# A change to a kernel

A Trainium2 kernel in raw Bass. Each change is traced through the code before it is run; then its result is given, and at the end why.

## The inputs

From the reference program:

~~~python
D_MODEL = 1024
BATCH = 1
SEQ = 1024
DEPTH = 1
DEC_BATCH = 1
DEC_SEQ = 64
PAST_LEN = 2048
CHUNK = 64
D_MIX = D_MODEL
POOL_WIDTH = D_MIX // 2
POOL_WINDOWS = (2, 4, 8, 16)
N_POOL_GROUPS = len(POOL_WINDOWS)
POOL_GROUP_W = POOL_WIDTH // N_POOL_GROUPS
POOL_HIST = max(POOL_WINDOWS) - 1
HEAD_DIM = 64
N_HEADS = (D_MIX - POOL_WIDTH) // HEAD_DIM
N_KV_HEADS = 2
GQ = N_HEADS // N_KV_HEADS
ATTN_WIDTH = N_HEADS * HEAD_DIM
KV_WIDTH = N_KV_HEADS * HEAD_DIM
IN_WIDTH = POOL_WIDTH + ATTN_WIDTH + 2 * KV_WIDTH
WINDOW = 128
PREV_CHUNKS = WINDOW // CHUNK
N_EXPERTS = 64
TOP_K = 6
N_EXPERT_GROUPS = 8
TOPK_GROUPS = 4
D_EXPERT = 256
D_SHARED = 256
ROUTED_SCALE = 2.5
EXPERT_BLOCK = 128
NORM_EPS = 1e-6
kernel_name = 'streaming_pool_swa_sink_moe'
_drawn_inputs = setup_inputs
def setup_inputs(seed: int = 0) -> dict:
    key = jax.random.key(seed)
    ks = jax.random.split(key, 24)
    def nrm(k, shape, scale):
        return jax.random.normal(k, shape, jnp.float32) * scale
    kv_rows = min(WINDOW, PAST_LEN)
    return {
        'x_prompt': nrm(ks[0], (BATCH, SEQ, D_MODEL), 1.0),
        'x_sample': nrm(ks[1], (DEC_BATCH, DEC_SEQ, D_MODEL), 1.0),
        'c_prompt': nrm(ks[2], (BATCH, D_MODEL), 1.0),
        'c_sample': nrm(ks[3], (DEC_BATCH, D_MODEL), 1.0),
        'state_pool': nrm(ks[4], (DEPTH, DEC_BATCH, POOL_HIST, POOL_WIDTH), 1.0),
        'cache_k': nrm(ks[5], (DEPTH, DEC_BATCH, kv_rows, N_KV_HEADS, HEAD_DIM), 1.0),
        'cache_v': nrm(ks[6], (DEPTH, DEC_BATCH, kv_rows, N_KV_HEADS, HEAD_DIM), 1.0),
        'w_ada': nrm(ks[7], (DEPTH, D_MODEL, 6 * D_MODEL), 0.5 * D_MODEL ** -0.5),
        'b_ada': nrm(ks[8], (DEPTH, 6 * D_MODEL), 0.02),
        'norm_gains': 1.0 + nrm(ks[9], (DEPTH, 4, D_MODEL), 0.05),
        'w_in': nrm(ks[10], (DEPTH, D_MODEL, IN_WIDTH), D_MODEL ** -0.5),
        'w_pool': nrm(ks[11], (DEPTH, N_POOL_GROUPS, POOL_GROUP_W, POOL_GROUP_W), POOL_GROUP_W ** -0.5),
        'pool_scale': 1.0 + nrm(ks[12], (DEPTH, POOL_WIDTH), 0.05),
        'attn_sinks': nrm(ks[13], (DEPTH, N_HEADS), 0.5),
        'w_out': nrm(ks[14], (DEPTH, D_MIX, D_MODEL), D_MIX ** -0.5),
        'w_router': nrm(ks[15], (DEPTH, D_MODEL, N_EXPERTS), D_MODEL ** -0.5),
        'router_bias': nrm(ks[16], (DEPTH, N_EXPERTS), 0.01),
        'w_gate': nrm(ks[17], (DEPTH, N_EXPERTS, D_MODEL, D_EXPERT), D_MODEL ** -0.5),
        'w_up': nrm(ks[18], (DEPTH, N_EXPERTS, D_MODEL, D_EXPERT), D_MODEL ** -0.5),
        'w_down': nrm(ks[19], (DEPTH, N_EXPERTS, D_EXPERT, D_MODEL), D_EXPERT ** -0.5),
        'ws_gate': nrm(ks[20], (DEPTH, D_MODEL, D_SHARED), D_MODEL ** -0.5),
        'ws_up': nrm(ks[21], (DEPTH, D_MODEL, D_SHARED), D_MODEL ** -0.5),
        'ws_down': nrm(ks[22], (DEPTH, D_SHARED, D_MODEL), D_SHARED ** -0.5),
    }
def setup_inputs(seed=0):
    import zlib
    import numpy as np
    out = dict(_drawn_inputs(seed))
    spreads = {}
    factors = {'attn_sinks': 8.0}
    for name, (base, spread) in spreads.items():
        noise = np.random.default_rng([zlib.crc32(name.encode()), seed]).standard_normal(out[name].shape)
        drawn = base * np.exp(spread * noise) if base else spread * noise
        out[name] = __import__('jax').numpy.asarray(drawn.astype(out[name].dtype))
    for name, factor in factors.items():
        out[name] = (out[name] * factor).astype(out[name].dtype)
    return out
~~~

## The kernel

This version passes the check below. Parts that the changes do not touch are left out, as marked.

~~~python
from contextlib import ExitStack
import concourse.bass as bass
from concourse import mybir
F32 = mybir.dt.float32
F32R = mybir.dt.float32r
BF16 = mybir.dt.bfloat16
I32 = mybir.dt.int32
U32 = mybir.dt.uint32
ALU = mybir.AluOpType
ACT = mybir.ActivationFunctionType
AX = mybir.AxisListType
P = 128
D = 1024
KD = D // P
SEQ, DEC = 1024, 64
N = SEQ + DEC
NT = -(-N // P)
ROWS = [min(P, N - P * t) for t in range(NT)]
# ... lines 19 to 22 left out
HIST = max(WINDOWS) - 1
HD = 64
# ... lines 25 to 28 left out
NE, TOPK, EG, TOPG = 64, 6, 8, 4
DE = 256
KF = DE // P
SCALE_R = 2.5
# ... lines 33 to 40 stand in the diff
PIECES = 4
WSLOT = KD * 2 * DE + KF * D
UL = HIST + SEQ + HIST + DEC
# ... lines 44 to 47 left out
for _c in range(2, SEQ // CHUNK):
    CHUNKS.append((64 * _c, 64 * (_c - 2), 192, "odd" if _c % 2 else "v", (_c - 2) // 2))
CHUNKS.append((SEQ, SEQ, 192, "v", SEQ // P))
def build(nc, x_prompt, x_sample, c_prompt, c_sample, state_pool, cache_k, cache_v, w_ada, b_ada,
# ... lines 52 to 54 left out
    with ExitStack() as ctx:
        def sb(name, shape, dt=F32):
            return ctx.enter_context(nc.sbuf_tensor(name, shape, dt))
        def sem(name):
            return ctx.enter_context(nc.semaphore(name))
        h2_rows = nc.dram_tensor("h2_rows", (N, D), F32, kind="Internal").ap()
        x1_rows = nc.dram_tensor("x1_rows", (N, D), F32, kind="Internal").ap()
        y_acc = nc.dram_tensor("y_acc", (N + P, D), F32, kind="Internal").ap()
        BIG, TR, XS, RW = RING * WSLOT, KD * N, NT * D, 4 * 2 * D
        arena = sb("arena", [P, BIG + TR + XS + RW])
        big = arena[:, 0:BIG]
        tr = arena[:, BIG:BIG + TR]
        xs = arena[:, BIG + TR:BIG + TR + XS]
        rowsb = arena[:, BIG + TR + XS:BIG + TR + XS + RW].rearrange("p (a c n) -> p a c n", a=4, c=2)
        def f32r_at(name, where, n):
            return nc.alloc_sbuf_tensor_at(name, [P, n], F32R, offset=SBUF_AT + 4 * where)
        lor = f32r_at("lo_ring", 0, BIG)
        hi_gu = f32r_at("hi_gate_up", BIG + TR, (HIS - 1) * WSLOT + 2 * KD * DE)
        hi_dn = f32r_at("hi_down", BIG + TR + 2 * KD * DE, (HIS - 1) * WSLOT + KF * D)
        MAT = KD * DE
        raw = [nc.alloc_sbuf_tensor_at(f"raw{m}", [P, (RING - 1) * WSLOT + MAT], F32, offset=SBUF_AT + 4 * MAT * m)
               for m in range(3)]
        assert WSLOT == 3 * MAT
        colv = sb("colv", [P, 100])
        sil = sb("sil", [P, KD, 2])
        mods = sb("mods", [P, 2 * KD, 2])
        a1 = sb("a1", [P, KD, 2])
        ident = sb("ident", [P, P])
        ones = sb("ones", [P, P])
        onesb = sb("onesb", [P, P], BF16)
        triub = sb("triub", [P, P], BF16)
        iota1 = sb("iota1", [P, P])
        base = sb("base", [P, TAB])
        padcol = sb("padcol", [P, 1])
        prow = sb("prow", [P, 1])
        iotae = sb("iotae", [P, NE])
        lower8 = sb("lower8", [P, EG, EG])
        rec = sb("rec", [P, 16])
        ss = sb("ss", [P, NT])
        rstd = sb("rstd", [P, NT])
        ss1 = sb("ss1", [P, NT])
        r1 = sb("r1", [P, NT])
        ss2 = sb("ss2", [P, NT])
        r2 = sb("r2", [P, NT])
        ss3 = sb("ss3", [P, NT])
        r3 = sb("r3", [P, NT])
        sink = sb("sink", [P, NJ])
        wrt = sb("wrt", [P, KD, NE])
# ... lines 103 to 111 stand in the diff
        lasti = sb("lasti", [1, NE], I32)
# ... lines 113 to 127 stand in the diff
               (at(0, KD * 512), at(WSLOT + KD * INW, KD * 512), at(WSLOT + KD * INW + KD * 512, KD * 512),
                tr_at(0, KD * 512))]
        q = at(0, NJ * N).rearrange("p (j n) -> p j n", j=NJ)
        kT = at(NJ * N, KL)
# ... lines 132 to 139 left out
        assert sF + 4 * D <= 3 * WSLOT and vat + 10 * KV <= 3 * WSLOT and NJ * N + KL <= WSLOT
        u = at(3 * WSLOT, NG * UL).rearrange("p (g n) -> p g n", g=NG)
        vodd = at(3 * WSLOT + NG * UL, 8 * KV).rearrange("p (t n) -> p t n", n=KV)
        assert NG * UL + 8 * KV <= WSLOT
        wpool = at(vat + 10 * KV, NG * P).rearrange("p (g n) -> p g n", g=NG)
        assert vat + 10 * KV + NG * P <= 3 * WSLOT
        at_g = [2 * WSLOT]
        Xh, Xl = f32r_tiles("Xh", sF + 2 * D, KD), f32r_tiles("Xl", sF + 3 * D, KD)
        aTsh, aTsl = f32r_tiles("aTsh", BIG + TR + WSLOT, KF), f32r_tiles("aTsl", BIG + TR + WSLOT + DE, KF)
        def g_buf(n):
            at_g[0] += n
            assert at_g[0] <= sF + 2 * D
            return at(at_g[0] - n, n)
        shy = [g_buf(D), g_buf(D)]
        sgs, ups, acts = g_buf(DE), g_buf(DE), g_buf(DE)
        actTs = g_buf(KF * P).rearrange("p (k n) -> p k n", k=KF)
# ... lines 156 to 161 left out
        assert WSLOT + 3 * D <= XS
# ... lines 163 to 166 left out
        def s_buf(n):
            at_s[0] += n
            assert at_s[0] <= NT * D
# ... lines 170 to 209 left out
        def pair(b):
            return ps[:, b:b + 2, :].rearrange("p b n -> p (b n)")
# ... lines 212 to 242 left out
        uz_s = sem("uz_s")
# ... lines 244 to 305 left out
        lo_gu = sem("lo_gu")
        lo_d = sem("lo_d")
        oh_s = sem("oh_s")
        slot_mm = sem("slot_mm")
        idx_s = sem("idx_s")
        gathered = sem("gathered")
        xt_mm = sem("xt_mm")
        xt_s = sem("xt_s")
        xtl_s = sem("xtl_s")
        gu_mm = sem("gu_mm")
        silu_s = sem("silu_s")
# ... lines 317 to 320 left out
        slot_col = sem("slot_col")
        dn_mm = sem("dn_mm")
        yw_s = sem("yw_s")
        added = sem("added")
# ... lines 325 to 330 left out
        def chained(eng, s):
            n = [0]
            def link(ins):
                n[0] += 1
                ins.then_inc(s, 1)
                eng.wait_ge(s, n[0])
# ... lines 337 to 361 left out
        def evac_group(eng, n, kind, c, a, n_):
            src = bank(n % 4)
            def copy(out, in_):
                return eng.activation(out, in_, ACT.Copy)
# ... lines 366 to 369 left out
            if kind == "pool":
                out, sc = hT[:, c, a:a + n_], colv[:, 96 + c:97 + c]
                return eng.activation(out, src[:, 0:n_], ACT.Copy, scale=sc)
# ... lines 373 to 380 left out
        def raw_of(e, m):
            return raw[m][:, bass.ds((e & (RING - 1)) * WSLOT, MAT)]
        def lo_of(e, m, n=1):
            return lor[:, bass.ds((e & (RING - 1)) * WSLOT + m * MAT, n * MAT)]
        def hi_of(e, m, n=1):
            if m == 2:
                return hi_dn[:, bass.ds((e & (HIS - 1)) * WSLOT, MAT)]
            return hi_gu[:, bass.ds((e & (HIS - 1)) * WSLOT + m * MAT, n * MAT)]
        def split_rest(eng, e, m):
            return eng.tensor_tensor(lo_of(e, m), raw_of(e, m), hi_of(e, m).bitcast(F32), ALU.subtract)
# ... lines 391 to 394 left out
        def sh_lo(m):
            return lor[:, 3 * WSLOT + m * MAT:3 * WSLOT + (m + 1) * MAT]
# ... lines 397 to 409 stand in the diff
            sp.dma_start(stg[0:48, :], b_ada[0].rearrange("(r n) -> r n", n=P)).then_inc(small_in, 16)
            sp.dma_start(stg[48:80, :], norm_gains[0].rearrange("g (r n) -> (g r) n", n=P)).then_inc(small_in, 16)
# ... lines 412 to 416 left out
            for t in range(6):
                sp.dma_start(xb[t][0:ROWS[t], :], rows_of(x_prompt, x_sample, t)).then_inc(x_in[t], 16)
# ... lines 419 to 422 left out
            for t in range(6, NT):
                sp.wait_ge(ht_mm, t - 5)
                sp.dma_start(xb[t - 6][0:ROWS[t], :], rows_of(x_prompt, x_sample, t)).then_inc(x_in[t], 16)
# ... lines 426 to 448 left out
            def load_gate_up(g, s):
                for m, v in enumerate((gate_v, up_v)):
                    src = v.rearrange("(g s) p n -> s g p n", s=RING)[s, bass.ds(g, 1)].rearrange("a p n -> (a p) n")
                    sp.dma_start(raw_at(m, s), src).then_inc(gu_slot[s], 16)
            def load_down(g, s):
                src = down_v.rearrange("(g s) p k n -> s g p k n", s=RING)[s, bass.ds(g, 1)].rearrange("a p k n -> (a p) k n")
                sp.dma_start(raw_at(2, s).rearrange("p (k n) -> p k n", k=KF), src).then_inc(dn_slot[s], 16)
# ... lines 456 to 460 left out
            for t in range(3):
                sp.dma_start(xf(t)[0:ROWS[t], :], rows_of(x_prompt, x_sample, t)).then_inc(x_in[t], 16)
            sp.dma_start(raw_at(0, 3), ws_gate[0].rearrange("(p k) n -> p (k n)", k=KD)).then_inc(wsh_s, 16)
            sp.dma_start(raw_at(1, 3), ws_up[0].rearrange("(p k) n -> p (k n)", k=KD)).then_inc(wsh_s, 16)
            sp.dma_start(raw_at(2, 3).rearrange("p (k n) -> p k n", k=KF), ws_down[0].rearrange("(k p) n -> p k n", p=P)).then_inc(wsh_s, 16)
            load_expert(0, 0)
            for t in range(NT):
                sp.wait_ge(x1_s, t + 1)
                sp.dma_start(x1_rows[P * t:P * t + ROWS[t], :], xf(t)[0:ROWS[t], :]).then_inc(x1_st[t % 3], 16)
                if 1 <= t < NT - 2:
# ... lines 471 to 473 left out
                    sp.dma_start(xf(u_)[0:ROWS[u_], :], rows_of(x_prompt, x_sample, u_)).then_inc(x_in[u_], 16)
                sp.wait_ge(h2_s, t + 1)
                sp.dma_start(h2_rows[P * t:P * t + ROWS[t], :], h2p[t % 2][0:ROWS[t], :]).then_inc(h2_st[t % 2], 16)
# ... lines 477 to 482 left out
            for t in range(NT):
                sp.wait_ge(shy_s, t + 1)
                sp.dma_start(y_acc[P * t:P * t + ROWS[t], :], shy[t % 2][0:ROWS[t], :]).then_inc(shy_st[t % 2], 16)
# ... lines 486 to 498 left out
            with sp.Fori(1, NE // RING) as g:
                for s in range(RING):
                    last_of = sp.value_load(lasti[0:1, :].rearrange("a (g s) -> a s g", s=RING)[:, s, bass.ds(g - 1, 1)],
                                            min_val=0, max_val=MAX_TILES - 1)
# ... lines 503 to 515 left out
            for t in range(NT):
                if D * t % WSLOT == 0:
                    e = NE - RING + D * t // WSLOT
                    last_of = sp.value_load(lasti[0:1, e:e + 1], min_val=e, max_val=MAX_TILES - 1)
# ... lines 520 to 526 stand in the diff
                sp.wait_ge(fin_s[t % 2], t // 2 + 1)
                sp.dma_start(rows_of(y_prompt, y_sample, t), x1_t(t)[0:ROWS[t], :]).then_inc(stored, 16)
            sp.wait_ge(stored, 16 * (2 + NT))
            sp.wait_ge(pool_st, 32)
        @block.gpsimd
        def _(pool):
# ... lines 533 to 535 left out
            pool.dma_start(rbias[:, :], router_bias[0:1, :].to_broadcast([P, NE])).then_inc(misc_in, 16)
            pool.dma_start(wrt[:, :, :].rearrange("p k n -> p (k n)"), w_router[0].rearrange("(p k) n -> p (k n)", k=KD)).then_inc(misc_in, 16)
            pool.dma_start(stin[:, :], state_pool[0, 0]).then_inc(misc_in, 16)
# ... lines 539 to 545 stand in the diff
            pool.memset(ones[:, :], 1.0)
            pool.memset(onesb[:, :], 1.0)
            link(pool.memset(triub[:, :], 1.0))
# ... lines 549 to 552 left out
            pool.iota(base[:, :], [[P, TAB]], base=0, channel_multiplier=0, **low)
            pool.iota(padcol[:, :], [[0, 1]], base=N + 1, channel_multiplier=1, **low)
# ... lines 555 to 560 left out
            pool.memset(wtab[:, :], 0.0).then_inc(const_pool, 1)
            pool.wait_ge(const_pool, 2)
            pool.wait_ge(ada_mm, 4)
            pool.memset(u[:, :, 0:HIST], 0.0).then_inc(uz_s, 1)
# ... lines 565 to 567 left out
            ins.then_inc(uz_s, 1)
            pool.wait_ge(uz_s, 2)
# ... lines 570 to 577 left out
            for t in range(NT):
# ... lines 579 to 581 left out
                pool.tensor_tensor(xf(t)[r, :], xf(t)[r, :], tmpf[r, :], ALU.add).then_inc(x1_s, 1)
# ... lines 583 to 586 left out
                pool.tensor_tensor(h2p[t % 2][r, :].rearrange("p (k q) -> p q k", k=KD),
                                   junkf[r, :].rearrange("p (q k) -> p q k", k=KD),
                                   rowsb[r, 2, c, :].rearrange("p (q k) -> p q k", k=KD), ALU.add).then_inc(h2_s, 1)
# ... lines 590 to 611 left out
                if t + 1 < NT:
                    sh_x(t + 1)
# ... lines 614 to 657 stand in the diff
                pool.tensor_tensor(x1_t(t)[r, :], x1_t(t)[r, :], y_t(t)[r, :], ALU.add).then_inc(fin_s[0], 1)
        @block.scalar
        def _(act):
# ... lines 661 to 665 left out
            for g in range(3):
                three = range(3 * g, 3 * g + 3)
                for t in three:
                    r = slice(0, ROWS[t])
                    act.wait_ge(x_in[t], 16)
                    ins = act.activation(pair(4)[r, :], xb[t % 6][r, :], ACT.Square, accum_out=ss[r, t:t + 1])
# ... lines 672 to 678 left out
                for t in three:
                    r = slice(0, ROWS[t])
                    act.activation(xb[t % 6][r, :], xb[t % 6][r, :], ACT.Copy, scale=rstd[r, t:t + 1]).then_inc(xn_s, 1)
                if g == 0:
                    for b in range(4):
                        act.wait_ge(ada_mm, b + 1)
                        act.activation(mrow[:, 512 * b:512 * (b + 1)], bank(b)[0:2, :], ACT.Copy).then_inc(mrow_s, 1)
            for n, (kind, c, a, n_) in enumerate(groups):
                act.wait_ge(proj_mm, n + 1)
                evac_group(act, n, kind, c, a, n_).then_inc(ev_s, 1)
                if n == N_PROJ - 1:
                    act.wait_ge(outs_mm, 2)
                    act.wait_ge(row_s, 8)
                    act.activation(outst_p[:, 0, :], bank(4)[0:HIST, :], ACT.Copy)
                    act.activation(outst_p[:, 1, :], bank(5)[0:HIST, :], ACT.Copy)
                    act.activation(outst_k[:, 0, :], bank(6)[:, 0:KV], ACT.Copy)
                    act.activation(outst_k[0:DEC, 1, :], bank(6)[0:DEC, KV:2 * KV], ACT.Copy).then_inc(outs_ev, 1)
# ... lines 696 to 700 left out
            def exps(n):
# ... lines 702 to 706 left out
                for j in range(NJ):
                    src = ps[:, 2 * (n % 2) + j // 2, 192 * (j % 2):192 * (j % 2) + nk]
                    ins = act.activation(probs[b][:, j, 0:nk], src, ACT.Exp, bias=small[:, b, 1, j:j + 1],
                                         scale=HD ** -0.5, accum_out=small[:, b, 4, j:j + 1])
                ins.then_inc(ex_s, 1)
            def copy_pta(n):
# ... lines 713 to 716 left out
                if nk >= 128:
                    act.activation(pta[n % 2], bank(4).rearrange("p (j n) -> p j n", j=NJ), ACT.Copy).then_inc(pta_s, 1)
# ... lines 719 to 725 left out
            def h2t_copy(t):
                act.wait_ge(h2t_mm, t + 1)
                act.activation(hT[:, :, P * t:P * t + ROWS[t]],
                               pair(4).rearrange("p (k n) -> p k n", k=KD)[:, :, 0:ROWS[t]], ACT.Copy).then_inc(h2t_s, 1)
            for t in range(NT):
# ... lines 731 to 734 left out
                act.activation(junkf[r, :], pair(2 * (t % 2))[r, :], ACT.Square, accum_out=ss1[r, t:t + 1]).then_inc(ssm_s, 1)
                if t >= 1:
                    h2t_copy(t - 1)
                if 3 <= t < 6:
                    act.wait_ge(wsh_s, 48)
                    act.activation(sh_hi(t - 3), sh_raw(t - 3), ACT.Copy).then_inc(wsh_hi, 1)
# ... lines 741 to 751 left out
            def round_x(t):
# ... lines 753 to 756 left out
                act.activation(Xh[:, :, r], hT[:, :, P * t:P * t + ROWS[t]], ACT.Copy).then_inc(xh_s, 1)
            def sh_silu(t):
# ... lines 759 to 762 left out
                act.activation(sgs[r, :], bank(4)[r, 0:DE], ACT.Silu).then_inc(shs_s, 1)
                act.activation(ups[r, :], bank(4)[r, DE:2 * DE], ACT.Copy).then_inc(shs_s, 1)
            def sh_tail(t):
# ... lines 766 to 769 left out
                act.activation(shy[t % 2][r, :], pair(0)[r, :], ACT.Copy).then_inc(shy_s, 1)
            def at_copy(t):
                r = slice(0, ROWS[t])
                act.wait_ge(sht_mm, t + 1)
                src = bank(5)[:, 0:DE].rearrange("p (k n) -> p k n", k=KF)[:, :, r]
                act.activation(actTs[:, :, r], src, ACT.Copy)
                act.activation(aTsh[:, :, r], src, ACT.Copy).then_inc(ath_s, 1)
# ... lines 777 to 791 left out
            def round_gate_up(e):
                act.wait_ge(gu_ready, e + 1)
                for m in range(2):
                    act.activation(hi_of(e, m), raw_of(e, m), ACT.Copy).then_inc(round_gu, 1)
            def round_down(e):
                act.wait_ge(dn_ready, e + 1)
                act.activation(hi_of(e, 2), raw_of(e, 2), ACT.Copy).then_inc(round_d, 1)
            def xt_copy(i):
                act.wait_ge(xt_mm, i + 1)
                act.activation(xTh, pair(0).rearrange("p (k n) -> p k n", k=KD), ACT.Copy).then_inc(xt_s, 1)
            def silu_of(i):
                act.wait_ge(gu_mm, i + 1)
                act.activation(sg, bank(4)[:, 0:DE], ACT.Silu).then_inc(silu_s, 1)
# ... lines 805 to 814 stand in the diff
            xt_copy(0)
            round_gate_up(1)
            round_down(0)
# ... lines 818 to 824 stand in the diff
                with act.If(f > 1):
                    round_gate_up(e + 1)
                act.wait_ge(gu_mm, i + 1)
                act.wait_ge(act_s, i)
                act.activation(sg, bank(4)[:, 0:DE], ACT.Silu).then_inc(silu_s, 1)
# ... lines 830 to 839 stand in the diff
                    act.wait_ge(y_in[t], 32)
                    ins = act.activation(pair(4)[r, :], y_t(t)[r, :], ACT.Square, accum_out=ss3[r, t:t + 1])
# ... lines 842 to 848 left out
        def _(dve):
# ... lines 850 to 858 left out
            def mean_eps(s):
                return dve.tensor_scalar(s, s, 1.0 / D, EPS, ALU.mult, ALU.add)
# ... lines 861 to 868 left out
            link(dve.tensor_tensor(mods[:, :, :], bank(6)[:, 0:4 * KD].rearrange("p (r c) -> p r c", c=2),
                                   colv[:, 0:2 * KD].unsqueeze(2).to_broadcast([P, 2 * KD, 2]), ALU.add))
            dve.scalar_tensor_tensor(a1[:, :, :], mods[:, KD:2 * KD, :], 1.0,
                                     colv[:, 48:48 + KD].unsqueeze(2).to_broadcast([P, KD, 2]), ALU.add, ALU.mult)\
# ... lines 873 to 888 left out
            def pooling():
                dve.wait_ge(ev_s, N_U)
                dve.wait_ge(outs_mm, 1)
                dve.wait_ge(uz_s, 1)
                for g, w in enumerate(WINDOWS):
# ... lines 894 to 898 left out
                    first = slice(HIST, HIST + w - 1)
# ... lines 900 to 903 left out
                    dve.tensor_copy(u[:, g, first], fix[:, 0:w - 1]).then_inc(pooled, 1)
                    dve.wait_ge(pooled, g + 1)
            for i, (_, kind, gain_row) in enumerate(VECS):
                for k in range(KD):
                    m = KD * i + k
                    dve.wait_ge(piece_in[m % PIECES], 16 * (m // PIECES + 1))
                    for c in range(2):
                        if k == 0:
                            dve.tensor_scalar(acc[c], piece[m % PIECES], sil[:, k, c:c + 1], None, ALU.mult).then_inc(acc_s, 1)
                        else:
                            dve.wait_ge(acc_s, 2 * m + c - 1)
                            dve.scalar_tensor_tensor(acc[c], piece[m % PIECES], sil[:, k, c:c + 1], acc[c],
                                                     ALU.mult, ALU.add).then_inc(acc_s, 1)
                dve.wait_ge(bg_in, 16 * sum(1 + (g is not None) for _, _, g in VECS[:i + 1]))
                dve.wait_ge(row_mm, i + 1)
                for c in range(2):
                    row = rowsb[:, kind, c, :]
                    link(dve.tensor_tensor(row, pair(6 if c == 0 else 4), brow, ALU.add))
                    if kind == 1:
                        dve.scalar_tensor_tensor(row, row, 1.0, grow, ALU.add, ALU.mult).then_inc(row_s, 1)
# ... lines 924 to 928 left out
            def maxima(n):
# ... lines 930 to 938 left out
                dve.tensor_tensor(v[:, 2, :], sink[:, :], v[:, 1, :], ALU.add).then_inc(mx_s, 1)
# ... lines 940 to 1039 left out
            link(dve.tensor_scalar(wp[:, :, :, 1], mask, 0.0, prow[:, 0:1], ALU.mult, ALU.add))
# ... lines 1041 to 1043 left out
            for j in range(1, NT):
                link(dve.scalar_tensor_tensor(ntl[:, :], cnt[:, :], float(P * j), ntl[:, :], ALU.is_gt, ALU.add))
            link(dve.tensor_tensor_scan(tend[:, :], ones[:, 0:NE], ntl[:, :], 0.0, ALU.mult, ALU.add))
            link(dve.tensor_tensor(tst[:, :], tend[:, :], ntl[:, :], ALU.subtract))
            link(dve.tensor_scalar(tst[:, :], tst[:, :], float(P), 1.0, ALU.mult, ALU.add))
            start9 = tst[:, :].unsqueeze(1).to_broadcast([P, NT, NE])
            dve.tensor_tensor(sel[:, 0:8, :], bank(6).rearrange("p (t e) -> p t e", e=NE), start9[:, 0:8, :], ALU.add)
            link(dve.tensor_tensor(sel[:, 8:9, :], bank(7)[:, 0:NE].unsqueeze(1), start9[:, 8:9, :], ALU.add))
            link(dve.tensor_tensor(pos.rearrange("p e t -> p t e"), sel, mask, ALU.mult))
            dve.tensor_scalar(lasti[:, :], tend[0:1, :], -1.0, None, ALU.add)
            link(dve.tensor_scalar(cnt, tend[:, :], float(P), None, ALU.mult))
            ef = score[0:1, 0:4, :].rearrange("p t e -> p (t e)")[:, 0:TAB]
            step = NT * NE * TOPK // NE
            for a in range(0, TAB, step):
                m = min(step, TAB - a)
# ... lines 1059 to 1061 left out
                link(dve.tensor_reduce(ef[:, a:a + m], past, AX.X, ALU.add))
            link(dve.tensor_scalar(ef, ef, float(NE - 1), None, ALU.min))
            first = rtmp[0:1, 0:TAB]
            link(dve.memset(first[:, 0:1], 1.0))
            link(dve.tensor_tensor(first[:, 1:TAB], ef[:, 1:TAB], ef[:, 0:TAB - 1], ALU.is_gt))
            link(dve.tensor_scalar(rtmp[0:1, TAB:2 * TAB], ef, float(NE - 1), 1.0, ALU.is_lt, ALU.add))
            dve.tensor_tensor(ftab[:, :], first, rtmp[0:1, TAB:2 * TAB], ALU.mult)
# ... lines 1069 to 1071 left out
            def one_hot(i):
                e = dve.value_load(etab[0:1, bass.ds(i, 1)], min_val=0, max_val=NE - 1)
# ... lines 1074 to 1080 stand in the diff
                dve.tensor_reduce(wtab[:, bass.ds(i, 1)], s[:, 2:5], AX.X, ALU.add).then_inc(dstep, 1)
                dve.wait_ge(dstep, 2 * i + 1)
# ... lines 1083 to 1089 stand in the diff
            def gate_up_rest(e):
                for m in range(2):
                    dve.wait_ge(round_gu, 2 * e + m + 1)
                    split_rest(dve, e, m).then_inc(lo_gu, 1)
            def xt_rest(i):
                dve.wait_ge(xt_s, i + 1)
                dve.tensor_tensor(xTl, pair(0).rearrange("p (k n) -> p k n", k=KD), xTh.bitcast(F32), ALU.subtract)\
                    .then_inc(xtl_s, 1)
            def at_rest(i):
# ... lines 1099 to 1124 stand in the diff
                with dve.If(f > 1):
                    gate_up_rest(e + 1)
# ... lines 1127 to 1140 stand in the diff
                mean_eps(ss3[:, three]).then_inc(fin_ms, 1)
                dve.wait_ge(fin_sq, g + 1)
                link(dve.reciprocal(r3[:, three], r3[:, three]))
                for t in range(3 * g, 3 * g + 3):
# ... lines 1145 to 1147 left out
                    if t % 2:
                        dve.wait_ge(fin_g, t + 1)
                        dve.tensor_tensor(x1_t(t)[r, :], x1_t(t)[r, :], y_t(t)[r, :], ALU.add).then_inc(fin_s[t % 2], 1)
        @block.tensor
        def _(pe):
            pe.wait_ge(const_pool, 1)
            pe.wait_ge(small_in, 16 * 5)
            pe.transpose(bank(7)[:, 0:100], stg[:, :], ident[0:100, 0:100]).then_inc(stg_t, 1)
            def transposes(t):
# ... lines 1157 to 1160 left out
                for k in range(KD):
                    ins = pe.transpose(pair(2 * (t % 2))[:, P * k:P * k + ROWS[t]], xb[t % 6][r, P * k:P * (k + 1)],
                                       ident[r, r])
# ... lines 1164 to 1171 left out
            for r_ in range(2 * KD):
                ins = pe.transpose(bank(6)[:, 2 * r_:2 * r_ + 2], mrow[:, P * r_:P * (r_ + 1)], ident[0:2, 0:2])
# ... lines 1174 to 1178 left out
            for g in range(NG):
                pe.transpose(bank(4)[:, HIST * g:HIST * (g + 1)], stin[:, P * g:P * (g + 1)], ident[0:HIST, 0:HIST])
            pe.transpose(bank(5)[:, 0:WIN], ckin[:, :], ident[:, :]).then_inc(misc_mm, 1)
# ... lines 1182 to 1192 left out
            for n, (kind, c, a, n_) in enumerate(groups):
# ... lines 1194 to 1226 left out
                if n == N_PROJ - 1:
                    pe.wait_ge(ev_s, N_PROJ)
                    pe.transpose(bank(6)[:, 0:KV], kT[:, SEQ - WIN:SEQ], ident[:, :])
                    pe.transpose(bank(6)[0:DEC, KV:2 * KV], kT[:, SEQ + WIN:KL], ident[:, :]).then_inc(outs_mm, 1)
# ... lines 1231 to 1317 left out
            def swiglu_out(b, ah, al, wh, wl):
                for half in range(2):
                    c = slice(512 * half, 512 * half + 512)
                    dh, dl = [w.rearrange("p (k n) -> p k n", k=KF) for w in (wh, wl)]
                    for k in range(KF):
                        ins = passes(bank(b + half), ah, al, dh[:, k, c], dl[:, k, c], k, k == 0, k == KF - 1)
# ... lines 1324 to 1331 left out
            def sh_t(t):
# ... lines 1333 to 1336 left out
                for k in range(KF):
                    ins = pe.transpose(bank(5)[:, P * k:P * k + ROWS[t]], acts[r, P * k:P * (k + 1)], ident[r, r])
                ins.then_inc(sht_mm, 1)
            for t in range(NT):
# ... lines 1341 to 1346 left out
                if t == 6:
# ... lines 1348 to 1351 left out
                            ins = pe.matmul(out, (triub if s == tt else onesb)[:, :], maskb[:, s, :],
                                            start=(s == 0), stop=(s == min(tt, NT - 1)))
                    ins.then_inc(rank_mm, 1)
            sh_t(NT - 1)
            sh_out(NT - 1)
            def slots(i):
                e = pe.value_load(etab[0:1, bass.ds(i, 1)], min_val=0, max_val=NE - 1)
                pe.wait_ge(oh_s, i + 1)
                for t in range(NT):
# ... lines 1361 to 1370 stand in the diff
            def expert_in(i):
                e = expert(i)
                pe.wait_ge(lo_gu, 2 * e + 2)
                pe.wait_ge(xtl_s, i + 1)
                swiglu_in(xTh, xTl, hi_of(e, 0, 2), lo_of(e, 0, 2)).then_inc(gu_mm, 1)
            def act_t(i):
                pe.wait_ge(act_s, i + 1)
                for k in range(KF):
                    ins = pe.transpose(bank(5)[:, P * k:P * (k + 1)], act_m[:, P * k:P * (k + 1)], ident[:, :])
                ins.then_inc(at_mm, 1)
            def expert_out(i):
                e = expert(i)
                pe.wait_ge(lo_d, e + 1)
                pe.wait_ge(atl_s, i + 1)
                swiglu_out(2, aTh, aTl, hi_of(e, 2), lo_of(e, 2)).then_inc(dn_mm, 1)
# ... lines 1386 to 1405 stand in the diff
            act_t(last)
            pe.wait_ge(yw_s, last + 1)
            expert_out(last)
_INS = ["x_prompt", "x_sample", "c_prompt", "c_sample", "state_pool", "cache_k", "cache_v", "w_ada", "b_ada",
        "norm_gains", "w_in", "w_pool", "pool_scale", "attn_sinks", "w_out", "w_router", "router_bias",
        "w_gate", "w_up", "w_down", "ws_gate", "ws_up", "ws_down"]
_OUTS = [(1, SEQ, D), (1, DEC, D), (1, 1, HIST, PW), (1, 1, WIN, 2, HD), (1, 1, WIN, 2, HD),
         (1, 1, HIST, PW), (1, 1, WIN, 2, HD), (1, 1, WIN, 2, HD)]
def kernel(**inputs):
# ... lines 1415 to 1420 left out
    for name in _INS:
        a = _np.asarray(inputs[name])
        if name == "w_in":
            qcols = a[..., PW:PW + 512].reshape(1, D, 2, NJ, HD).transpose(0, 1, 3, 2, 4).reshape(1, D, 512)
            a = _np.concatenate([a[..., :PW], qcols, a[..., PW + 512:]], axis=-1)
# ... lines 1426 to 1433 left out
~~~

## The check

Each version is built for the chip and then run in the instruction-level simulator with its race detector on. The run must end, and the outputs must be finite and agree with the reference within bounds. A version can fail by a data race, a semaphore race, a deadlock, NaN or inf, wrong values, a read of memory that it has not written, or a refusal by the build. The simulator fills memory that was never written with NaN and refuses most reads of bytes that still belong to an earlier tile.

## Change 1, to the kernel above

~~~diff
--- before.py
+++ after.py
@@ -33,8 +33,9 @@
 EPS = 1e-6
 MAX_TILES = -(-(N * TOPK + NE * P) // P)
 GROUPS, GROUP = 7, 8
-assert NE + GROUPS * GROUP >= MAX_TILES
-TAB = NE + GROUPS * GROUP + 3
+AHEAD = 3
+assert NE - 1 + GROUPS * GROUP >= MAX_TILES and GROUP % 2 == 0 and NE % 2 == 0
+TAB = NE + GROUPS * GROUP + AHEAD
 RING = 4
 HIS = 2
 SBUF_AT = 16512
@@ -103,9 +104,9 @@
         rbias = sb("rbias", [P, NE])
         wtab = sb("wtab", [P, TAB])
         itab = sb("itab", [P, TAB])
-        idxg = sb("idxg", [P, 1], I32)
-        idxs = sb("idxs", [P, 1], I32)
-        wcol = sb("wcol", [P, 1])
+        idxg = [sb(f"idxg{b}", [P, 1], I32) for b in range(2)]
+        idxs = [sb(f"idxs{b}", [P, 1], I32) for b in range(2)]
+        wcol = [sb(f"wcol{b}", [P, 1]) for b in range(2)]
         sl = sb("sl", [P, 4])
         etab = sb("etab", [1, TAB], I32)
         ftab = sb("ftab", [1, TAB], I32)
@@ -113,15 +114,15 @@
         hT = tr[:, :].rearrange("p (k n) -> p k n", k=KD)
         def tr_at(at, n):
             return tr[:, at:at + n]
-        xg = tr_at(0, D)
-        yw = tr_at(D, D)
-        oh = tr_at(2 * D, NT * P // 2).bitcast(BF16).rearrange("p (t s) -> p t s", t=NT)
-        sg = tr_at(3 * D, DE)
-        act_m = tr_at(3 * D + DE, DE)
+        xg = [tr_at(0, D), tr_at(D, D)]
+        yw = [tr_at(2 * D, D), tr_at(3 * D, D)]
+        oh = tr_at(4 * D, NT * P // 2).bitcast(BF16).rearrange("p (t s) -> p t s", t=NT)
+        sg = tr_at(5 * D, DE)
+        act_m = tr_at(5 * D + DE, DE)
         def f32r_tiles(name, where, k):
             return f32r_at(name, where, k * P)[:, :].rearrange("p (k n) -> p k n", k=k)
-        xTh, xTl = f32r_tiles("xTh", BIG + 4 * D, KD), f32r_tiles("xTl", BIG + 5 * D, KD)
-        aTh, aTl = f32r_tiles("aTh", BIG + 6 * D, KF), f32r_tiles("aTl", BIG + 6 * D + DE, KF)
+        xTh, xTl = f32r_tiles("xTh", BIG + 6 * D, KD), f32r_tiles("xTl", BIG + 7 * D, KD)
+        aTh, aTl = f32r_tiles("aTh", BIG + 8 * D, KF), f32r_tiles("aTl", BIG + 5 * D + 2 * DE, KF)
         def at(a, n):
             return big[:, a:a + n]
         ada = [a_.rearrange("p (k n) -> p k n", k=KD) for a_ in
@@ -397,13 +398,20 @@
         def sh_hi(m):
             return hi_dn[:, 0:MAT] if m == 2 else hi_gu[:, m * MAT:(m + 1) * MAT]
         def tiles(eng, tile, last):
-            with eng.Fori(1, NE) as i:
-                tile(i)
+            with eng.Fori(0, NE // 2 - 1) as p:
+                tile(p * 2 + 1, 1)
+                tile(p * 2 + 2, 0)
             with eng.Fori(0, GROUPS) as g:
-                with eng.If(g * GROUP + NE <= last):
-                    with eng.Fori(0, GROUP) as j:
-                        with eng.If(g * GROUP + NE + j <= last):
-                            tile(g * GROUP + NE + j)
+                with eng.If(g * GROUP + (NE - 1) <= last):
+                    with eng.Fori(0, GROUP // 2) as p:
+                        for odd in (1, 0):
+                            i = g * GROUP + p * 2 + (NE - odd)
+                            with eng.If(i <= last):
+                                tile(i, odd)
+        def last_tile(eng, last, step):
+            for odd in range(2):
+                with eng.If((last & 1) == odd):
+                    step(last, odd)
         block = ctx.enter_context(nc.Block())
         @block.sync
         def _(sp):
@@ -520,7 +528,7 @@
                     sp.wait_ge(dn_mm, last_of + 1)
                 sp.dma_start(x1_t(t)[0:ROWS[t], :], x1_rows[P * t:P * t + ROWS[t], :]).then_inc(y_in[t], 16)
             last = sp.value_load(lasti[0:1, NE - 1:NE], min_val=NE - 1, max_val=MAX_TILES - 1)
-            sp.wait_ge(added, 16 * (last + 2))
+            sp.wait_ge(added, 16 * (last + 3))
             for t in range(NT):
                 sp.dma_start(y_t(t)[0:ROWS[t], :], y_acc[P * t:P * t + ROWS[t], :]).then_inc(y_in[t], 16)
             for t in range(NT):
@@ -539,7 +547,8 @@
             pool.dma_start(ckin[:, :], cache_k[0, 0].rearrange("s h d -> s (h d)")).then_inc(misc_in, 16)
             pool.dma_start(k_s[0, 0, 0:DEC], cache_k[0, 0, DEC:WIN]).then_inc(pool_st, 16)
             pool.dma_start(v_s[0, 0, 0:DEC], cache_v[0, 0, DEC:WIN]).then_inc(pool_st, 16)
-            pool.dma_start(y_acc[N:N + P, :], x_prompt[0, 0:P, :]).then_inc(added, 16)
+            for r in (0, P // 2):
+                pool.dma_start(y_acc[N + r:N + r + P // 2, :], x_prompt[0, r:r + P // 2, :]).then_inc(added, 16)
             link(pool.memset(ident[:, :], 0.0))
             pool.affine_select(out=ident[:, :], in_=ident[:, :], compare_op=ALU.not_equal, fill=1.0, base=0,
                                pattern=[[-1, P]], channel_multiplier=1).then_inc(const_pool, 1)
@@ -614,44 +623,47 @@
             sh_act(NT - 1)
             for b in range(2):
                 pool.wait_ge(shy_st[b], 16 * ((NT + 1 - b) // 2))
-            pool.wait_ge(added, 16)
+            pool.wait_ge(added, 32)
             gather_bound, add_bound = pool.to_reg(N - 1), pool.to_reg(N + P - 1)
-            def gather(i):
+            def gather(i, b):
                 pool.wait_ge(idx_s, i + 1)
                 pool.sem_inc(pool_turn, 1)
-                pool.indirect_dma_start(out=xg, out_offset=None, in_=h2_rows,
-                                        in_offset=bass.IndirectOffsetOnAxis(ap=idxg[:, 0:1], axis=0),
+                pool.indirect_dma_start(out=xg[b], out_offset=None, in_=h2_rows,
+                                        in_offset=bass.IndirectOffsetOnAxis(ap=idxg[b][:, 0:1], axis=0),
                                         bounds_check=gather_bound, oob_is_err=False).then_inc(gathered, 16)
-            def scatter_add(i):
+            def scatter_add(i, b):
                 pool.wait_ge(yw_s, i + 2)
                 pool.sem_inc(pool_turn, 1)
-                pool.indirect_dma_start(out=y_acc, out_offset=bass.IndirectOffsetOnAxis(ap=idxs[:, 0:1], axis=0),
-                                        in_=yw, in_offset=None, bounds_check=add_bound,
+                pool.indirect_dma_start(out=y_acc, out_offset=bass.IndirectOffsetOnAxis(ap=idxs[b][:, 0:1], axis=0),
+                                        in_=yw[b], in_offset=None, bounds_check=add_bound,
                                         compute_op=ALU.add).then_inc(added, 16)
             def down_rest(e):
                 pool.wait_ge(round_d, e + 1)
                 split_rest(pool, e, 2).then_inc(lo_d, 1)
             pool.wait_ge(shd_mm, NT)
-            pool.memset(xg, 0.0).then_inc(uz_s, 1)
+            for b in range(2):
+                ins = pool.memset(xg[b], 0.0)
+            ins.then_inc(uz_s, 1)
             pool.wait_ge(uz_s, 3)
-            gather(0)
+            gather(0, 0)
+            gather(1, 1)
             pool.wait_ge(xt_mm, 1)
-            gather(1)
+            gather(2, 0)
+            down_rest(0)
+            pool.wait_ge(xt_mm, 2)
+            gather(3, 1)
             pool.wait_ge(tables, 1)
             last = pool.value_load(lasti[0:1, NE - 1:NE], min_val=NE - 1, max_val=MAX_TILES - 1)
-            down_rest(0)
-            pool.wait_ge(xt_mm, 2)
-            gather(2)
-            def tile(i):
+            def tile(i, odd):
                 f = pool.value_load(ftab[0:1, bass.ds(i, 1)], min_val=0, max_val=2)
                 e = pool.value_load(etab[0:1, bass.ds(i, 1)], min_val=0, max_val=NE - 1)
-                pool.wait_ge(xt_mm, i + 2)
-                gather(i + 2)
                 with pool.If(f > 0):
                     down_rest(e)
-                scatter_add(i - 1)
+                pool.wait_ge(xt_mm, i + 2)
+                gather(i + AHEAD, 1 - odd)
+                scatter_add(i - 1, 1 - odd)
             tiles(pool, tile, last)
-            scatter_add(last)
+            last_tile(pool, last, scatter_add)
             for t in range(0, NT, 2):
                 r = slice(0, ROWS[t])
                 pool.wait_ge(fin_g, t + 1)
@@ -805,10 +817,10 @@
             def at_copy(i):
                 act.wait_ge(at_mm, i + 1)
                 act.activation(aTh, bank(5)[:, 0:DE].rearrange("p (k n) -> p k n", k=KF), ACT.Copy).then_inc(at_s, 1)
-            def y_of(i):
+            def y_of(i, b):
                 act.wait_ge(slot_col, i + 1)
                 act.wait_ge(dn_mm, i + 1)
-                act.activation(yw, pair(2), ACT.Copy, scale=wcol[:, 0:1]).then_inc(yw_s, 1)
+                act.activation(yw[b], pair(2), ACT.Copy, scale=wcol[b][:, 0:1]).then_inc(yw_s, 1)
             act.wait_ge(tables, 1)
             act.wait_ge(shd_mm, NT)
             round_gate_up(0)
@@ -818,7 +830,7 @@
             silu_of(0)
             xt_copy(1)
             last = act.value_load(lasti[0:1, NE - 1:NE], min_val=NE - 1, max_val=MAX_TILES - 1)
-            def tile(i):
+            def tile(i, odd):
                 f = act.value_load(ftab[0:1, bass.ds(i, 1)], min_val=0, max_val=2)
                 e = act.value_load(etab[0:1, bass.ds(i, 1)], min_val=0, max_val=NE - 1)
                 at_copy(i - 1)
@@ -830,10 +842,10 @@
                 xt_copy(i + 1)
                 with act.If(f > 0):
                     round_down(e)
-                y_of(i - 1)
+                y_of(i - 1, 1 - odd)
             tiles(act, tile, last)
             at_copy(last)
-            y_of(last)
+            last_tile(act, last, y_of)
             for g in range(3):
                 for t in range(3 * g, 3 * g + 3):
                     r = slice(0, ROWS[t])
@@ -1074,7 +1086,7 @@
                 dve.scalar_tensor_tensor(oh, pos[:, bass.ds(e, 1), :].rearrange("p a t -> p t a").to_broadcast([P, NT, P]),
                                          base[:, bass.ds(i, 1)], iota1[:, :].unsqueeze(1).to_broadcast([P, NT, P]),
                                          ALU.subtract, ALU.is_equal).then_inc(oh_s, 1)
-            def slots(i):
+            def slots(i, b):
                 s = bank(6)
                 dve.wait_ge(slot_mm, i + 1)
                 dve.tensor_reduce(sl[:, 0:1], s[:, 0:2], AX.X, ALU.add)
@@ -1083,7 +1095,7 @@
                 dve.tensor_scalar(sl[:, 1:2], sl[:, 0:1], 0.0, padcol[:, 0:1], ALU.is_equal, ALU.mult).then_inc(dstep, 1)
                 dve.wait_ge(dstep, 2 * i + 2)
                 dve.scalar_tensor_tensor(itab[:, bass.ds(i, 1)], sl[:, 0:1], -1.0, sl[:, 1:2], ALU.add, ALU.add)
-                dve.scalar_tensor_tensor(idxg[:, 0:1], sl[:, 0:1], -1.0, sl[:, 1:2], ALU.add, ALU.add).then_inc(idx_s, 1)
+                dve.scalar_tensor_tensor(idxg[b][:, 0:1], sl[:, 0:1], -1.0, sl[:, 1:2], ALU.add, ALU.add).then_inc(idx_s, 1)
             def act_of(i):
                 dve.wait_ge(silu_s, i + 1)
                 dve.tensor_tensor(act_m, sg, bank(4)[:, DE:2 * DE], ALU.mult).then_inc(act_s, 1)
@@ -1099,26 +1111,28 @@
                 dve.wait_ge(at_s, i + 1)
                 dve.tensor_tensor(aTl, bank(5)[:, 0:DE].rearrange("p (k n) -> p k n", k=KF), aTh.bitcast(F32), ALU.subtract)\
                     .then_inc(atl_s, 1)
-            def slot_columns(i):
-                dve.tensor_copy(wcol[:, 0:1], wtab[:, bass.ds(i, 1)])
-                dve.tensor_copy(idxs[:, 0:1], itab[:, bass.ds(i, 1)]).then_inc(slot_col, 1)
+            def slot_columns(i, b):
+                dve.tensor_copy(wcol[b][:, 0:1], wtab[:, bass.ds(i, 1)])
+                dve.tensor_copy(idxs[b][:, 0:1], itab[:, bass.ds(i, 1)]).then_inc(slot_col, 1)
             dve.sem_inc(yw_s, 1)
             one_hot(0)
-            slots(0)
+            slots(0, 0)
             gate_up_rest(0)
+            one_hot(1)
+            slots(1, 1)
             xt_rest(0)
-            one_hot(1)
+            one_hot(2)
             dve.wait_ge(gathered, 16)
-            slots(1)
+            slots(2, 0)
             gate_up_rest(1)
-            one_hot(2)
             act_of(0)
             xt_rest(1)
+            one_hot(3)
             dve.wait_ge(gathered, 32)
-            slots(2)
-            one_hot(3)
+            slots(3, 1)
+            one_hot(4)
             last = dve.value_load(lasti[0:1, NE - 1:NE], min_val=NE - 1, max_val=MAX_TILES - 1)
-            def tile(i):
+            def tile(i, odd):
                 f = dve.value_load(ftab[0:1, bass.ds(i, 1)], min_val=0, max_val=2)
                 e = dve.value_load(etab[0:1, bass.ds(i, 1)], min_val=0, max_val=NE - 1)
                 at_rest(i - 1)
@@ -1127,14 +1141,14 @@
                 act_of(i)
                 xt_rest(i + 1)
                 dve.wait_ge(gathered, 16 * (i + 2))
-                slots(i + 2)
+                slots(i + AHEAD, 1 - odd)
                 dve.wait_ge(added, 16 * i)
-                slot_columns(i - 1)
-                one_hot(i + 3)
+                slot_columns(i - 1, 1 - odd)
+                one_hot(i + AHEAD + 1)
             tiles(dve, tile, last)
             at_rest(last)
             dve.wait_ge(added, 16 * (last + 1))
-            slot_columns(last)
+            last_tile(dve, last, slot_columns)
             for g in range(3):
                 three = slice(3 * g, 3 * g + 3)
                 dve.wait_ge(fin_ss, g + 1)
@@ -1361,10 +1375,10 @@
                     ins = pe.matmul(bank(6)[:, 0:5], oh[:, t, :], wp[:, t, bass.ds(e, 1), :].rearrange("p a c -> p (a c)"),
                                     start=(t == 0), stop=(t == NT - 1))
                 ins.then_inc(slot_mm, 1)
-            def x_t(i):
+            def x_t(i, b):
                 pe.wait_ge(gathered, 16 * (i + 1))
                 for k in range(KD):
-                    ins = pe.transpose(pair(0)[:, P * k:P * (k + 1)], xg[:, P * k:P * (k + 1)], ident[:, :])
+                    ins = pe.transpose(pair(0)[:, P * k:P * (k + 1)], xg[b][:, P * k:P * (k + 1)], ident[:, :])
                 ins.then_inc(xt_mm, 1)
             def expert(i):
                 return pe.value_load(etab[0:1, bass.ds(i, 1)], min_val=0, max_val=NE - 1)
@@ -1386,20 +1400,22 @@
             pe.wait_ge(tables, 1)
             pe.wait_ge(shy_s, NT)
             slots(0)
-            x_t(0)
             pe.wait_ge(idx_s, 1)
             slots(1)
-            expert_in(0)
-            x_t(1)
+            x_t(0, 0)
             pe.wait_ge(idx_s, 2)
             slots(2)
+            expert_in(0)
+            x_t(1, 1)
+            pe.wait_ge(idx_s, 3)
+            slots(3)
             last = pe.value_load(lasti[0:1, NE - 1:NE], min_val=NE - 1, max_val=MAX_TILES - 1)
-            def tile(i):
+            def tile(i, odd):
                 act_t(i - 1)
                 expert_in(i)
-                x_t(i + 1)
-                pe.wait_ge(idx_s, i + 2)
-                slots(i + 2)
+                x_t(i + 1, 1 - odd)
+                pe.wait_ge(idx_s, i + AHEAD)
+                slots(i + AHEAD)
                 pe.wait_ge(yw_s, i)
                 expert_out(i - 1)
             tiles(pe, tile, last)
~~~

### Trace

1. The diff, in order.
 - Constants: `AHEAD = 3`, new assert, `TAB = NE + GROUPS * GROUP + AHEAD`.
 - `idxg`, `idxs`, `wcol` become pairs.
 - `tr`: `xg`, `yw` become pairs; `oh`, `sg`, `act_m`, `xTh`, `xTl`, `aTh`, `aTl` move.
 - `tiles` runs pairs with a static parity; `last_tile` is new.
 - sync: final `added` wait becomes `16 * (last + 3)`.
 - gpsimd: pad-row initialisation of `y_acc` becomes two DMAs on `added`; `gather`/`scatter_add` take a buffer; prologue and tile reordered, gathering `i + AHEAD`.
 - scalar: `y_of(i, b)`.
 - vector: `slots(i, b)`, `slot_columns(i, b)`, one tile deeper.
 - tensor: `x_t(i, b)`, slots one tile deeper; banks 0, 1 and 6 as before.

2. Layout. `TR = KD * N` = 8704 = 8D + 512. `xg` fills 0..2D, `yw` 2D..4D, `oh` 4D..4D+576, `sg` and `act_m` 5D..5D+512, `aTl` 5D+512..5D+768, `xTh` 6D..7D, `xTl` 7D..8D, `aTh` 8D..8D+256. Nothing overlaps and the end is inside `tr`. SBUF growth is three [P, 1] columns.

3. Loop bounds. `MAX_TILES` = ceil((6528 + 8192)/128) = 115, so `last` is at most 114. The old `Fori(1, NE)` followed by `NE` shows an exclusive end. The new one gives p = 0..30, tiles 1..62, and the groups start at 63, up to 63 + 55 = 118 under the guard `i <= last`. `TAB` = 123; `one_hot(i + AHEAD + 1)` reaches 118 on tile 114. The bounds fit.

4. Parity. Tile 1 has odd = 1: `gather(4, 0)`, `scatter_add(0, 0)`, `slots(4, 0)`, `x_t(2, 0)`. Tile 2 has odd = 0: `gather(5, 1)`, `scatter_add(1, 1)`. Tile 63 uses `NE - odd` = 63 with odd = 1. `last_tile` takes `last & 1`. Each buffer is index mod 2 at writer and reader.

5. Can the prologue deadlock? DVE does one_hot(0), slots(0), one_hot(1), slots(1), then xt_rest(0). PE does slots(0), slots(1) after `idx_s` 1, then x_t(0), then slots(2) after `idx_s` 2, needing `oh_s` 3 from `one_hot(2)`, which DVE issues after xt_rest(0). `expert_in(0)` needs `lo_gu` 2 and `xtl_s` 1, both issued earlier on DVE. `slots(3)` needs `one_hot(3)`, after xt_rest(1), itself after x_t(1). Pool's `down_rest(0)` needs `round_d` 1 from ACT, issued without needing gather(3). No cycle appears.

6. Steady state, tile i. PE's `expert_out(i - 1)` needs `lo_d` for the expert of tile i-1, whose `down_rest` ran in Pool tile i-1 at the latest. Pool waits `xt_mm` i+2, made by x_t(i+1), which needs gather(i+1), issued in tile i-2. `scatter_add(i - 1)` waits `yw_s` i+1; counting the seed `dve.sem_inc(yw_s, 1)`, this is y_of(i-1). No hang is visible.

7. Are the new buffers written before read? `memset(xg[b])` covers both, on one in-order Pool queue, and the last one's increment is waited with `uz_s` 3. `yw[b]` is written by y_of before its scatter. Both closed, apart from cross-core completion of two memsets, where each core works on its own 16 partitions in order.

8. How many gathers are in flight on `gathered`? Before the change, `gather(1)` stood behind `pool.wait_ge(xt_mm, 1)`, and x_t(0) had itself waited for `gathered` 16. So one gather was outstanding and its 16 were the only increments that could meet the next wait. Now:
 `gather(0, 0)`
 `gather(1, 1)`
 Between them stands only `pool.wait_ge(idx_s, 2)`. DVE's slots(1) needs PE's `slots(1)`, which waits `idx_s` 1 and `oh_s` 2 and stands before x_t(0). None of these waits for `gathered`. Both gathers can therefore be outstanding.

9. What does `pe.wait_ge(gathered, 16 * (i + 1))` in x_t(0, 0) then prove? It needs 16 in total. Gather 0 brings 16 in engine-by-engine steps and gather 1 brings 16 on the same semaphore. The Trainium skill's DMA page says that two DMAs in flight on one semaphore can satisfy such a wait with the later one's early completions, and that there should be one semaphore per in-flight slot. It also says that the same queue does not order completion. A value of 16 could be 9 + 7, so `xg[0]` may be read while gather 0 still writes. The transpose has no other wait on that gather.

10. Does the steady state restore it? Before `gather(i + 3)`, `xt_mm` i+2 nominally proves gathers through i+1; gather(i+2) is still open. The wait for 16(i+3) in x_t(i+2) may then be met by a mixture of gathers i+2 and i+3. The DVE wait `gathered, 16 * (i + 2)`, which protects `idxg[b]` against slots(i+3), has the same flaw: gathers i+1 and i+2 can overlap. On trip i = 1, gathers 2 and 3 mix at a wait for 48.

11. The scatters. The split initialisation gives 32, so scatter j's total is 16(j+3). DVE's `added` wait of 16·i before `slot_columns(i - 1)` now covers scatters through i-3; it used to cover i-2 (16(j+2)). With i = 2: the wait for 32 is met by initialisation alone, so scatter(1) can issue once y_of(1) is done while scatter(0) is still adding. `wcol`, `idxs` and `yw` are paired, which guards these buffers in count. The destination `y_acc` is not paired.

12. Can two scatters touch the same row? Each token goes to six experts, so tiles of different experts share rows, and pad rows `N + p` can recur too. The DMA page of the skill says that an accumulate next to another access of the same bytes loses an update and that the earlier semaphore must be waited for. So consecutive scatter-adds are also unordered on DRAM. In addition, later waits on `added` can mix scatters, for example scatters 0 and 1 at the wait for 48.

13. The final sync wait `16 * (last + 3)` counts all initialisation and all last+1 scatters, so it is a full total and unambiguous. `pool.wait_ge(added, 32)` is likewise a full total.

14. Weighing. The count totals, parity and layout are consistent, so a hang or wrong index is unlikely. Two ordering faults remain. The first met is at tile 0: the wait on `gathered` for 16 with two gathers outstanding, met by increments of either. The scatter overlap on `y_acc` is a data race, arising only from tile 1 on. The forecast is a semaphore race reported on `gathered`, with the `y_acc` data race as the alternative if the checker takes one queue's increments as ordered.

Verdict before the run: it fails with a semaphore race (chance of passing: 13 in 100).

### Result

The version failed with a semaphore race.

~~~text
SemaphoreRace: PE (I-5874) waits for semaphore $225 gathered >= 16, which can be met by Pool (I-760) (incremented it to 16) and also by Pool (I-763) (incremented it to 32): on hardware the wait may pass after either.
~~~

## Trying a fix

Step 9 found it: PE's (I-5874) `gathered` wait for 16 is `x_t(0, 0)`; Pool's I-760 and I-763 are `gather(0, 0)` and `gather(1, 1)`. Each buffer needs its own count. Steps 11 and 12's `added` fault is mended too: initialisation DMAs and scatter-adds run one after another.

~~~diff
--- before.py
+++ after.py
@@ -310,5 +310,5 @@
         slot_mm = sem("slot_mm")
         idx_s = sem("idx_s")
-        gathered = sem("gathered")
+        gathered = [sem(f"gathered{b}") for b in range(2)]
         xt_mm = sem("xt_mm")
         xt_s = sem("xt_s")
@@ -549,4 +549,6 @@
             pool.dma_start(v_s[0, 0, 0:DEC], cache_v[0, 0, DEC:WIN]).then_inc(pool_st, 16)
             for r in (0, P // 2):
+                if r:
+                    pool.wait_ge(added, 16)
                 pool.dma_start(y_acc[N + r:N + r + P // 2, :], x_prompt[0, r:r + P // 2, :]).then_inc(added, 16)
             link(pool.memset(ident[:, :], 0.0))
@@ -631,7 +633,8 @@
                 pool.indirect_dma_start(out=xg[b], out_offset=None, in_=h2_rows,
                                         in_offset=bass.IndirectOffsetOnAxis(ap=idxg[b][:, 0:1], axis=0),
-                                        bounds_check=gather_bound, oob_is_err=False).then_inc(gathered, 16)
+                                        bounds_check=gather_bound, oob_is_err=False).then_inc(gathered[b], 16)
             def scatter_add(i, b):
                 pool.wait_ge(yw_s, i + 2)
+                pool.wait_ge(added, 16 * (i + 2))
                 pool.sem_inc(pool_turn, 1)
                 pool.indirect_dma_start(out=y_acc, out_offset=bass.IndirectOffsetOnAxis(ap=idxs[b][:, 0:1], axis=0),
@@ -1123,5 +1126,5 @@
             xt_rest(0)
             one_hot(2)
-            dve.wait_ge(gathered, 16)
+            dve.wait_ge(gathered[0], 16)
             slots(2, 0)
             gate_up_rest(1)
@@ -1129,5 +1132,5 @@
             xt_rest(1)
             one_hot(3)
-            dve.wait_ge(gathered, 32)
+            dve.wait_ge(gathered[1], 16)
             slots(3, 1)
             one_hot(4)
@@ -1141,5 +1144,5 @@
                 act_of(i)
                 xt_rest(i + 1)
-                dve.wait_ge(gathered, 16 * (i + 2))
+                dve.wait_ge(gathered[1 - odd], 8 * (i + (2 + odd)))
                 slots(i + AHEAD, 1 - odd)
                 dve.wait_ge(added, 16 * i)
@@ -1377,5 +1380,5 @@
                 ins.then_inc(slot_mm, 1)
             def x_t(i, b):
-                pe.wait_ge(gathered, 16 * (i + 1))
+                pe.wait_ge(gathered[b], 8 * (i + (2 - b)))
                 for k in range(KD):
                     ins = pe.transpose(pair(0)[:, P * k:P * (k + 1)], xg[b][:, P * k:P * (k + 1)], ident[:, :])
~~~

Gather i+2 follows `x_t(i)`, so each `gathered[b]` has one gather open; tile i's total is 8(i + 2 - b). Scatter i waits for 16(i + 2), the initialisation plus every earlier scatter, which orders the adds on `y_acc` and makes the vector engine's `added` waits unambiguous. The buffers stay paired. The risks are one more semaphore, another register-valued wait on Pool, and a left-out use of `gathered`; a pass is likely. Chance of passing: 82 in 100.

The patched version passed the check.

The pass confirms the patched version as a whole, which was not run on a chip. The patch cures the fault: each `gathered[b]` has one open gather at a time. The new `added` wait gives up any overlap of scatter-adds, as their shared rows in `y_acc` require, and keeps the paired buffers and the deeper gathers. No run tested the `added` hunks alone, so the need for ordering the two initialisation DMAs is not proven. Neither that order nor the scatter's wait is needed to make the vector engine's wait `added, 16 * i` unambiguous for i = 1, which counts one of the two increments; the trace does not weigh this wait. Both increments have arrived by then in any case, because `pool.wait_ge(added, 32)` stands before `gather(0, 0)`, for which the vector engine has waited.

## Why change 1 failed

A wait on a count proves one DMA only if an increment that it does not count is ordered after the wait, or after the increments that it counts. Before the change, `pool.wait_ge(xt_mm, 1)` before `gather(1)` supplied that order. In the patched version it again holds on each parity: `gather(2, 0)` stands behind `xt_mm` 1.

The scatter-adds on `y_acc` need a rule of their own: an accumulate reads its row and writes it later, so the next one on that row must wait for the earlier one's completion.

A chip could compute wrong values too. The Trainium skill's DMA page gives the reason: increments arrive engine by engine, and two DMAs in flight on one semaphore can fill a wait early, as seen on trn2. PE could then transpose part of `xg[0]` before it lands.

The trace in hindsight. The forecast was right, and steps 8 and 9 decided it. The result settles the alternative that step 14 left open: the checker does not take one queue's increments as ordered. It left the `y_acc` overlap of steps 11 and 12 open, which the message does not report. The patched version does not have that fault: `pool.wait_ge(added, 16 * (i + 2))` is exactly the total through scatter i - 1.

To carry over. When a prefetch is deepened so that two DMAs can be in flight, check each wait on their shared semaphore for increments from the later one, and recount any wait whose starting total the change moves.
